# A change to a kernel

A Trainium2 kernel in raw Bass. Each change is traced through the code before it is run; then its result is given, and at the end why.

## The inputs

From the reference program:

~~~python
D_MODEL = 1024
BATCH = 1
SEQ = 512
DEPTH = 1
HEAD_DIM = 64
ROPE_DIM = HEAD_DIM // 4
ROPE_THETA = 500000.0
DIFF_HEADS = 4
DIFF_V_DIM = 2 * HEAD_DIM
NSA_HEADS = 8
NSA_KV_HEADS = 2
NSA_GROUP = NSA_HEADS // NSA_KV_HEADS
N_BRANCH = 3
CMP_BLOCK = 32
CMP_STRIDE = 16
CMP_HIDDEN = 4 * HEAD_DIM
SEL_BLOCK = 64
SEL_TOP_N = 16
WINDOW = 512
D_FF = 2816
Q_BLOCK = 128
SEL_Q_CHUNK = 64
MIX_WIDTH = DIFF_HEADS * DIFF_V_DIM + NSA_HEADS * HEAD_DIM
IN_SIZES = (DIFF_HEADS * 2 * HEAD_DIM, DIFF_HEADS * 2 * HEAD_DIM, DIFF_HEADS * DIFF_V_DIM,
            NSA_HEADS * HEAD_DIM) + (NSA_KV_HEADS * HEAD_DIM,) * 6 + (NSA_HEADS * N_BRANCH,)
IN_WIDTH = sum(IN_SIZES)
EPS = 1e-6
NEG_INF = -1e30
FORCE_SCORE = 1e9
DEPTH_2 = 2
N_MEM = 256
MIX_WIDTH_2 = D_MODEL
MEM_HEADS = 4
MEM_WIDTH = MEM_HEADS * HEAD_DIM
MAIN_WIDTH = MIX_WIDTH_2 - MEM_WIDTH
SB_HEADS = MAIN_WIDTH // HEAD_DIM
CONV_WIDTH = 3
D_FF_2 = -(-8 * D_MODEL // (3 * 256)) * 256
N_A_LAYERS = DEPTH_2 // 2
def setup_inputs(seed=0):
    out = dict(first_inputs(seed))
    for name, value in second_inputs(seed + 1).items():
        if name != "x":
            out[name + "_2"] = value
    return out
def setup_inputs(seed=0):
    import zlib
    import numpy as np
    out = dict(_drawn_inputs(seed))
    spreads = {}
    factors = {'lambda_k1': 8.0,
     'lambda_q2': 8.0,
     'cmp_pe_k': 8.0,
     'mix_norm_2': 3.147,
     'kv_norm_2': 37.273,
     'ffn_norm_2': 4.401,
     'mem_norm_2': 8.0,
     'final_norm_2': 8.23}
    for name, (base, spread) in spreads.items():
        noise = np.random.default_rng([zlib.crc32(name.encode()), seed]).standard_normal(out[name].shape)
        drawn = base * np.exp(spread * noise) if base else spread * noise
        out[name] = jnp.asarray(drawn.astype(out[name].dtype))
    for name, factor in factors.items():
        out[name] = (out[name] * factor).astype(out[name].dtype)
    return out
~~~

## The kernel

This version passes the check below. Parts that the changes do not touch are left out, as marked.

~~~python
from contextlib import ExitStack
import numpy as np
import concourse.bass as bass
from concourse import mybir
P = 128
S = 512
NT = S // P
D = 1024
KC = D // P
FF = 2816
FC = FF // P
M = 256
DH = 64
# ... lines 14 to 16 left out
NCMP = 31
# ... lines 18 to 20 left out
RING = 4
LOADS = RING // 2
PARTS = [("gu0", 2 * FC), ("down0", FC), ("mem0", 4),
         ("proj1", 31), ("out1", 8), ("gu1", 2 * FC), ("down1", FC), ("mem1", 4),
# ... lines 25 to 28 left out
for _name, _n in PARTS:
    U0[_name] = _u
    _u += _n
NUNITS = _u
NLOAD = -(-NUNITS // RING) * RING
GAINS = ["mem", "ff1_pre", "ff1_post", "mix_pre", "mix_post", "ff2_pre", "ff2_post",
         "mixA", "ffnA", "kv", "mixB", "ffnB", "final"]
GCOL = {g: KC * i for i, g in enumerate(GAINS)}
# ... lines 37 to 42 left out
K_ONE, K_NEG, K_TRI, K_ID, K_COS, K_SIN, K_ROW = 0, 128, 256, 384, 512, 1024, 1536
NCONST = K_ROW + 32
B_ID, B_CAUSAL, B_STRICT, B_CMP = 0, 128, 256, 384
NCONSTB = B_CMP + NT * 32
# ... lines 47 to 59 stand in the diff
              + [x for j in range(4) for x in (("dk", j), ("w1k", j))] + [("ks", 0), ("kw", 0), ("dq", 0), ("dq", 1), ("w1v", 0), ("dq", 2), ("w1v", 1), ("dq", 3), ("w1v", 2),
                 ("nq", 0), ("w1v", 3), ("nq", 1), ("nq", 2), ("nq", 3)]),
    "mem1": [("mk", 2), ("mk", 3), ("mv", 2), ("mv", 3)],
    "projA": [("qa", 0), ("qa", 1)] + [x for c in range(6) for x in (("cg", c), ("cu", c), ("cb", c))],
# ... lines 64 to 68 left out
def bank_of(part, n, t):
    slot = n + (len(PROJ["projB"]) if part == "kv" else 0)
    if part not in MEM_BESIDE or slot < 4:
        return dict(slot=slot, bank=n % 4, free=t - 3 if n >= 4 else 0, after=False)
    if part == "kv" and slot >= 16:
        return dict(slot=slot, bank=slot - (14 if slot < 18 else 12), free=0, after=True)
    if slot >= 18:
        return dict(slot=slot, bank=slot - 16, free=0, after=True)
    return dict(slot=slot, bank=slot % 2, free=t - 3 if slot < 6 else t - 1, after=False)
def mem_event(part, slot):
    slots = MEM_SLOTS[MEM_BESIDE[part]] if part in MEM_BESIDE else ()
    return slots.index(slot) if slot in slots else None
OUT_ORDER = {"out1": tuple(range(KC)), "outA": (0, 1, 2, 3, 4, 6, 7, 5), "outB": (6, 7, 0, 1, 2, 3, 4, 5)}
# ... lines 82 to 87 left out
for _part, _units in PROJ.items():
    JOBS[_part] = []
    _n = 0
# ... lines 91 to 148 left out
def number_quads():
    plans, s, q, e, o = {}, 0, 0, 0, 0
    for part in ("mix1", "mixA", "mixB"):
        plans[part] = attention_quads(part)
        for x in plans[part]:
            x["q"], x["e"], x["o"] = q, e, o
            for m, y in enumerate(x["members"]):
# ... lines 156 to 163 left out
ATT, NSTEP = number_quads()
EVENTS = {part: attention_events(qs) for part, qs in ATT.items()}
QUADS = [x for part in ("mix1", "mixA", "mixB") for x in ATT[part]]
# ... lines 167 to 172 stand in the diff
Y_ORDER = {"down0": (5, 6, 7, 0, 1, 2, 3, 4), "down1": (5, 6, 7, 0, 1, 2, 3, 4)}
XBANK = (0, 1, 2, 3, 4, 7, 5, 6)
LASTX = (0, 0, KC - 1, KC - 1)
SIDE = {"ff1": 2, "proj1": 2, "ff2": 3, "projA": 2, "ffnA": 2, "projB": 2, "kv": 2, "ffnB": 2}
SSQ_AT = {"ff1": 3, "proj1": 3, "ff2": 4, "projA": 3, "ffnA": 3, "projB": 3, "ffnB": 3}
# ... lines 178 to 181 left out
def program(nc, xT, memT, wstream, small, consts, constsb, out):
    F, R, BF = mybir.dt.float32, mybir.dt.float32r, mybir.dt.bfloat16
    ALU, ACT, AX = mybir.AluOpType, mybir.ActivationFunctionType, mybir.AxisListType
    ctx = ExitStack()
    with ctx:
        def sb(name, shape, dt=F):
            return ctx.enter_context(nc.sbuf_tensor(name, shape, dt))
        def sem(name):
            return ctx.enter_context(nc.semaphore(name))
        X = sb("X", [P, KC, S])
        XH = sb("XH", [P, KC, S], R)
        XL = sb("XL", [P, KC, S], R)
        W = sb("WORK", [P, FC, S])
        RAW = sb("RAW", [P, RING, D])
        WH = sb("WH", [P, RING, KC, P], R)
        WL = sb("WL", [P, RING, KC, P], R)
        HH = sb("HH", [P, 2, S], R)
        HL = sb("HL", [P, 2, S], R)
        RSTD = sb("RSTD", [P, S])
        LNV = sb("LNV", [P, S])
        SQ = sb("SQ", [P, 2, S])
# ... lines 203 to 207 left out
        PT = sb("PT", [P, 2, S])
        CST = sb("CST", [P, NCONST])
        CSB = sb("CSB", [P, NCONSTB], BF)
# ... lines 211 to 218 left out
        HID = sb("HID", [P, 2, 2, 2 * NCMP])
        KCT = sb("KCT", [P, 32])
        VC = sb("VC", [32, P])
        EPSB = sb("EPSB", [P, 1])
        RSTDM = sb("RSTDM", [P, M])
        LT = sb("LT", [P, 2, S])
        PS = ctx.enter_context(nc.psum_tensor("PS", [P, 8, S], F))
        Q = W
# ... lines 227 to 235 left out
        BH = HH[:, :, :].rearrange("p a b -> p (a b)")[:, 0:16 * 2 * NCMP].rearrange("p (l n) -> p l n", l=16)
        BL = HL[:, :, :].rearrange("p a b -> p (a b)")[:, 0:16 * 2 * NCMP].rearrange("p (l n) -> p l n", l=16)
        BT = PT[:, :, :].rearrange("p a b -> p (a b)")[:, 0:16 * 2 * NCMP]
        ONES, NEGS, TRI = CST[:, K_ONE:K_ONE + P], CST[:, K_NEG:K_NEG + P], CST[:, K_TRI:K_TRI + P]
        IDF = CST[:, K_ID:K_ID + P]
# ... lines 241 to 247 left out
        IDB = CSB[:, B_ID:B_ID + P]
        def split_x(stage, k, cols=S):
# ... lines 250 to 253 left out
        def gain(name, k):
            return SM[:, GCOL[name] + k:GCOL[name] + k + 1]
# ... lines 256 to 268 left out
        sq_ready = sem("sq_ready")
        sq_added = sem("sq_added")
        ssq_done = sem("ssq_done")
        ln_done = sem("ln_done")
        rstd_ready = sem("rstd_ready")
# ... lines 274 to 287 left out
        y_scaled = sem("y_scaled")
# ... lines 289 to 310 left out
        conv_done = sem("conv_done")
        sb_qk, sb_clip, sb_exp, sb_ln = sem("sb_qk"), sem("sb_clip"), sem("sb_exp"), sem("sb_ln")
        sb_l, sb_hi, sb_lo = sem("sb_l"), sem("sb_hi"), sem("sb_lo")
        sb_tri, sb_a, sb_pv, sb_o = sem("sb_tri"), sem("sb_a"), sem("sb_pv"), sem("sb_o")
        sums_ready = sem("sums_ready")
        out_ready, stored = sem("out_ready"), sem("stored")
        def sb_cols(t, width):
            at = (t // 8 % 2) * (P, 2 * P, 0, 0)[t % 8 // 2]
            return slice(at, at + width)
        SBSTEPS = [(2 * c + r, j) for c in range(6) for j in range(NT - 1, -1, -1) for r in range(2)]
        def y_wait(eng, part, k):
            if part.startswith("out"):
                eng.wait_ge(unit_done, U0[part] + k + 1)
                return
            n = Y_ORDER[part].index(k) if part in Y_ORDER else k
# ... lines 326 to 329 left out
        def x_wait(eng, part, k):
            own = X_ON_DVE[part]
            a = sum(len(X_ON_DVE[p]) for p in POSTS[:POSTS.index(part)])
            if k in own:
                eng.wait_ge(xd_ready, a + own.index(k) + 1)
            else:
                eng.wait_ge(xp_ready, KC * POSTS.index(part) - a + k + 1 - sum(n < k for n in own))
# ... lines 337 to 342 left out
        def _(sp):
            def load_x(j):
                sp.dma_start(X[:, 2 * j:2 * j + 2, :].rearrange("p a b -> p (a b)"),
                             xT[:, 2 * j * S:(2 * j + 2) * S]).then_inc(x_in[j], 16)
            sp.dma_start(SM[:, :], small).then_inc(small_in, 16)
            sp.dma_start(RAW[:, 0, :], wstream[0][:, 0:D]).then_inc(first_in, 16)
            load_x(0)
            sp.dma_start(RAW[:, 1, :], wstream[0][:, D:2 * D]).then_inc(loaded[0], 16)
# ... lines 351 to 353 left out
            sp.dma_start(CST[:, :], consts).then_inc(consts_in, 16)
            for s in range(1, LOADS):
                sp.dma_start(RAW[:, 2 * s:2 * s + 2, :].rearrange("p a b -> p (a b)"),
                             wstream[s]).then_inc(loaded[s], 16)
            sp.dma_start(CSB_IN, constsb).then_inc(consts_in, 16)
            with sp.Fori(1, NLOAD // RING) as i:
                for s in range(LOADS):
                    sp.wait_ge(split_ready, i * RING + (2 * s + 2 - RING))
                    sp.dma_start(RAW[:, 2 * s:2 * s + 2, :].rearrange("p a b -> p (a b)"),
                                 wstream[bass.ds(i * LOADS + s, 1)].rearrange("o p n -> (o p) n")
                                 ).then_inc(loaded[s], 16)
            for k in range(KC):
                sp.wait_ge(out_ready, k + 1)
                sp.dma_start(out[:, k, :], W[:, k, :]).then_inc(stored, 16)
            sp.wait_ge(stored, 16 * KC)
        @block.gpsimd
        def _(pool):
            def split_unit(v, i=None):
                s = v % RING
# ... lines 373 to 388 left out
            def update_x(part):
                for k in range(KC):
                    if k in X_ON_DVE[part]:
                        continue
                    pool.wait_ge(y_scaled, KC * POSTS.index(part) + k + 1)
                    pool.tensor_tensor(X[:, k, :], X[:, k, :], TMP[:, k % 2, :],
                                       ALU.add).then_inc(xp_ready, 1)
            def low_softplus(a, b):
                for t, (h, j) in list(enumerate(SBSTEPS))[a:b]:
# ... lines 398 to 402 left out
            split_units(0, U0["gu1"] + POOL_X_AT)
            update_x("out1")
            split_units(U0["gu1"] + POOL_X_AT, U0["outB"] + 2)
            low_softplus(0, 8)
            split_units(U0["outB"] + 2, U0["outB"] + RING)
            low_softplus(8, len(SBSTEPS))
            split_units(U0["outB"] + RING, NLOAD)
        @block.scalar
        def _(act):
            def round_unit(v, i=None):
                if v >= NLOAD:
                    return
                n = 16 * (v // RING + 1)
# ... lines 416 to 419 left out
                act.activation(WH[:, v % RING, :, :].rearrange("p a b -> p (a b)"), RAW[:, v % RING, :],
                               ACT.Copy).then_inc(hi_done, 1)
# ... lines 422 to 425 left out
            def round_x(src, gain_name, ready, chunks=range(KC)):
                for k in chunks:
                    ready(k)
                    act.activation(split_x(gain_name, k)[0], src(k), ACT.Copy, scale=gain(gain_name, k)
                                   ).then_inc(xh_ready, 1)
            def squares(name, src, n, ready=None, after=None):
                for k in range(n):
                    if ready:
                        ready(k)
                    if k >= 2:
                        act.wait_ge(sq_added, ADD0[name] + max(k - 2, 1))
                    act.activation(SQ[:, k % 2, :], src(k), ACT.Square).then_inc(sq_ready, 1)
                    if after:
                        after(k)
            def rstd(name, n, bank, dst=None, cols=S):
                act.wait_ge(ssq_done, NIDX[name] + 1)
                ln = LNV[:, :] if dst is None else dst
                act.activation(ln, PS[:, bank, 0:cols], ACT.Ln, bias=EPSB[:, 0:1],
                               scale=1.0 / (n * P)).then_inc(ln_done, 1)
                act.wait_ge(ln_done, NIDX[name] + 1)
                act.activation(RSTD[:, :] if dst is None else dst, ln, ACT.Exp,
                               scale=-0.5).then_inc(rstd_ready, 1)
            def rstd_mem():
                rstd("mem", KC, 6, RSTDM[:, :], M)
            def mem_split(l, n):
# ... lines 451 to 453 left out
                elif 2 <= n < 6:
                    act.wait_ge(mem_in, 16 * (l + 1))
                    for k in (2 * n - 4, 2 * n - 3):
                        act.activation(split_x("mem", k)[0], mem_piece(k), ACT.Copy, scale=gain("mem", k)
# ... lines 458 to 464 stand in the diff
                    if k == KC - 1 and before_last:
                        before_last()
                    ready(k)
# ... lines 468 to 474 stand in the diff
            def pre_norm_mem(name, part, mem):
                n = KC * POSTS_MEM.index(mem)
                def copy_back(k):
                    act.wait_ge(xn_ready, KC * XN["proj1" if mem == "mem0" else "projA"] + k + 1)
                    act.activation(X[:, k, :], PS[:, XBANK[k], :], ACT.Copy).then_inc(xc_done, 1)
                for k in range(KC):
                    if k == 0:
                        refill(mem, 1, 0)
                    if k == 2:
                        refill(mem, 1, 1)
# ... lines 485 to 487 left out
                    act.activation(XH[:, k, :], PS[:, XBANK[k], :], ACT.Copy, scale=gain(name, k)
# ... lines 489 to 491 left out
                    if k in (4, 5):
                        refill(mem, 1, k - 2)
                copy_back(KC - 1)
                squares(name, lambda k: X[:, k, :], KC, lambda k: act.wait_ge(xc_done, n + k + 1))
# ... lines 496 to 498 left out
            def post_norm(name, part):
                def ready(k):
# ... lines 501 to 507 left out
            def post_norm_mem(name, part):
                order = Y_ORDER[part]
                def after(n):
                    if order[n] in YC:
                        act.activation(YC[order[n]], PS[:, order[n], :], ACT.Copy).then_inc(y_copied, 1)
                squares(name, lambda n: PS[:, order[n], :], KC, lambda n: y_wait(act, part, order[n]), after)
# ... lines 514 to 518 left out
            def round_o(chunks, ready):
                for k in chunks:
                    ready(k)
                    act.activation(XH[:, k, :], W[:, k, :], ACT.Copy).then_inc(xh_ready, 1)
            def x_updated(stage):
                return lambda k: act.wait_ge(x_ready, KC * XU[stage] + k + 1)
            def x_normed(part):
                return lambda k: x_wait(act, part, k)
            def xh_left(part, stage):
                def ready(k):
                    n = OUT_ORDER[part].index(k)
                    if n < KC - 1:
                        act.wait_ge(xh_used, (KC - 1) * XH_USERS.index(part) + n + 1)
# ... lines 532 to 535 left out
            def gate_up(l):
                u0 = U0[f"gu{l}"]
                def step(f, slot, i=None):
# ... lines 539 to 546 left out
                    act.activation(SQ[:, slot, :], TMP[:, slot, :], ACT.Silu).then_inc(silu_done, 1)
# ... lines 548 to 555 left out
                for k in range(2):
                    act.wait_ge(h_ready, FC * l + k + 1)
                    act.activation(HH[:, k, :], W[:, k, :], ACT.Copy).then_inc(hk_hi, 1)
                step(FC - 2, 0)
                step(FC - 1, 1)
            def down(l):
# ... lines 562 to 564 left out
                act.activation(XH[:, LASTX[l], :], W[:, FC - 1, :], ACT.Copy).then_inc(last_hi, 1)
# ... lines 566 to 580 left out
            def refill(part, n, off=0):
                for u in range(U0[part] + off, U0[part] + off + n):
                    unit(u)
                    round_unit(u + RING)
# ... lines 585 to 661 left out
            def round_b(kv):
                act.wait_ge(b_tmp, 16 * (kv + 1))
                act.activation(HH[:, :, :].rearrange("p a b -> p (a b)")[:, 0:32 * NCMP], BT,
                               ACT.Copy).then_inc(b_hi, 1)
# ... lines 666 to 669 left out
            def raw_hidden():
                act.activation(Y0[0:2 * NCMP, 0:256], PS[0:2 * NCMP, 6, 0:256], ACT.Copy).then_inc(hid_raw, 1)
            def sb_exp_ln(t):
                e = ESLOT[t % 4][:, 0:S - SBSTEPS[t][1] * P]
                act.wait_ge(sb_clip, t + 1)
                act.activation(e, e, ACT.Exp).then_inc(sb_exp, 1)
                act.wait_ge(sb_exp, t + 1)
                act.activation(e, e, ACT.Ln, bias=1.0).then_inc(sb_ln, 1)
# ... lines 678 to 714 left out
            def next_input(part, closed):
                if part == "projA":
                    chunks = OUT_ORDER["outA"][6:7] if closed else OUT_ORDER["outA"][0:6]
                elif part == "projB":
                    chunks = (KC - 1,) if closed else range(KC - 1)
                else:
                    return
                for k in chunks:
                    if k < KC - 1:
                        act.wait_ge(xh_used, (KC - 1) * XH_USERS.index(part) + k + 1)
                    if part == "projB":
                        act.activation(XH[:, k, :], X[:, k, :], ACT.Copy, scale=gain("kv", k)).then_inc(xh_ready, 1)
                    else:
# ... lines 728 to 731 left out
                        act.activation(XH[:, k, :], W[:, k, :], ACT.Copy).then_inc(xh_ready, 1)
# ... lines 733 to 738 left out
            round_x(lambda k: X[:, k, :], "ff1_pre", x_loaded, range(2))
            round_unit(1)
            pre_norm("ff1_pre", x_loaded, chunks=range(2, KC), middle=lambda: (round_unit(2), round_unit(3)))
            act.wait_ge(lam_sum, 1)
            act.activation(LAM[:, 2:4], PS[:, 6, 0:2], ACT.Exp).then_inc(lam_exp, 1)
            act.activation(SUMS[:, :, :].rearrange("p a b -> p (a b)"), CST[:, K_NEG:K_NEG + 2 * P],
                           ACT.Copy).then_inc(sums_ready, 1)
# ... lines 746 to 752 left out
            act.wait_ge(cmp_done, 1)
            act.activation(KCT[:, 0:NCMP], PS[:, 6, 0:NCMP], ACT.Copy).then_inc(cmp_taken, 1)
            act.activation(VC[0:NCMP, :], PS[0:NCMP, 7, 0:P], ACT.Copy).then_inc(cmp_taken, 1)
# ... lines 756 to 762 stand in the diff
            post_norm_mem("ff2_post", "down1")
            pre_norm_mem("mixA", "down1", "mem1")
            project("projA")
            round_o((5,), lambda k: act.wait_ge(conv_done, k + 1))
            refill("outA", KC - 1)
            pre_norm("ffnA", xh_left("outA", "mixA"))
# ... lines 769 to 771 left out
            pre_norm("mixB", x_updated("ffnA"), lambda: refill("down2", 2, FC - 2))
# ... lines 773 to 775 left out
            def sb_weights(t):
# ... lines 777 to 780 left out
                act.activation(ASLOT[t % 4][:, 0:w], PS[:, t % SBANKS, 0:w], ACT.Exp).then_inc(sb_a, 1)
# ... lines 782 to 786 left out
            round_o(OUT_ORDER["outB"], lambda k: act.wait_ge(sb_o, k + 1) if k < 6 else
                    act.wait_ge(o_taken, 10 + k - 5))
            refill("outB", KC - 1)
            pre_norm("ffnB", xh_left("outB", "mixB"))
            gate_up(3)
            down(3)
            tables()
            squares("final", lambda k: X[:, k, :], KC, x_updated("ffnB"))
            refill("down3", 2, FC - 2)
            rstd("final", KC, 0)
        @block.tensor
        def _(pe):
            def three(o, wh, wl, xh, xl, start, stop):
                pe.matmul(o, wh, xh, start=start, stop=False)
                pe.matmul(o, wh, xl, start=False, stop=False)
                return pe.matmul(o, wl, xh, start=False, stop=stop)
            def have(u, i=None):
                pe.wait_ge(split_ready, u + 1 if i is None else i * RING + (u + 1))
            def features(u, bank, stage, cols=S, first=False, i=None, release=False):
                have(u, i)
                for k in range(KC):
                    if first:
                        pe.wait_ge(xn_ready, KC * XN[stage] + k + 1)
                    mm = three(PS[:, bank, 0:cols], WH[:, u % RING, k, :], WL[:, u % RING, k, :],
                               *split_x(stage, k, cols), k == 0, k == KC - 1)
                    if release and k < KC - 1:
                        mm.then_inc(xh_used, 1)
                mm.then_inc(unit_done, 1)
            def side_by_side(units, stage, alone=0, join=0, copied=None):
                steps = [(k, units[0]) for k in range(alone)] + [(k, x) for x in units[1:] for k in range(alone)]
                steps += [(k, x) for k in range(alone, KC) for x in units]
                for n, (k, (u, bank)) in enumerate(steps):
                    if k == 0 or n == 0:
                        if (u, bank) == units[0] and not alone:
                            for v, _ in units:
                                have(v)
                        elif alone:
                            have(u)
                    if k == 0 and join and (u, bank) == units[1]:
                        pe.wait_ge(taken, join)
                    if k == 0 and stage == "ff2" and bank == 2:
                        pe.wait_ge(y_scaled, KC * POSTS.index("out1") + 3)
                    if k == 0 and copied is not None:
                        pe.wait_ge(xc_done, copied + bank + 1)
                    if (u, bank) == units[0]:
                        pe.wait_ge(xn_ready, KC * XN[stage] + k + 1)
                    mm = three(PS[:, bank, :], WH[:, u % RING, k, :], WL[:, u % RING, k, :],
                               *split_x(stage, k), k == 0, k == KC - 1)
                    if k == KC - 1:
                        mm.then_inc(unit_done, 1)
            def mem_units(part, norm):
                copied = 3 * POSTS_MEM.index(part)
                if part == "mem0":
                    pe.wait_ge(y_copied, 2)
                    pe.wait_ge(mem_sum, 1)
                    pe.matmul(PS[:, 6, 0:M], ONES, MEM_ACC, start=True, stop=True).then_inc(ssq_done, 1)
                for j, x in enumerate(JOBS[part]):
# ... lines 844 to 849 left out
                    if j == 2 and part == "mem0":
                        pe.wait_ge(ln_done, NIDX["mem"] + 1)
                    for k in range(KC):
                        mm = three(PS[:, 5 + j // 2, (j % 2) * M:(j % 2 + 1) * M], WH[:, u % RING, k, :],
# ... lines 854 to 857 left out
                    mm.then_inc(unit_done, 1)
            def ssq(name, bank):
                if name.startswith("sub"):
# ... lines 861 to 873 stand in the diff
                u0 = U0[f"gu{l}"]
                n = SIDE[stage]
                side_by_side([(u0 + j, j) for j in range(n)], stage, 2 if stage == "ff1" else 0)
                for j in range(n, 4):
                    if j == SSQ_AT[stage]:
# ... lines 879 to 881 left out
                        if l == 0:
                            pe.wait_ge(lam_prod, 1)
                            pe.matmul(PS[:, 6, 0:2], ONES, LAM[:, 0:2], start=True, stop=True).then_inc(lam_sum, 1)
# ... lines 885 to 897 left out
            def down(l):
                u0 = U0[f"down{l}"]
                def step(k, order=range(KC), i=None):
# ... lines 901 to 904 left out
                    for c in order:
                        if k == 0 and c == 0:
                            pe.wait_ge(gu_free, FC * (l + 1))
                        mm = three(PS[:, c, :], WH[:, u % RING, c, :], WL[:, u % RING, c, :],
                                   HH[:, k % 2, :], HL[:, k % 2, :], k == 0, False)
                    mm.then_inc(unit_done, 1)
# ... lines 911 to 920 left out
                for c in range(KC + LAG_C):
                    for k, n in ((FC - 2, c), (FC - 1, c - LAG_C)):
# ... lines 923 to 933 left out
                        mm = three(PS[:, bank, :], WH[:, (u0 + k) % RING, bank, :],
                                   WL[:, (u0 + k) % RING, bank, :], hi, lo, False, k == FC - 1)
                        if n == KC - 1:
                            mm.then_inc(unit_done, 1)
                        elif k == FC - 1:
                            mm.then_inc(y_done, 1)
            def flip(x):
# ... lines 941 to 947 left out
                for t in range(2 if x["kind"] == "mv" else NT):
                    mm = pe.transpose(PS[:, flip_bank(x), t * P:(t + 1) * P], turned_in[:, t * P:(t + 1) * P], IDF)
                mm.then_inc(flipped, 1)
            def compress(x):
                kv, t, u = int(x["kind"] == "w1v"), x["j"], x["u"]
                have(u)
                if t == 0:
# ... lines 955 to 957 left out
                    else:
                        pe.wait_ge(rstd_ready, NIDX["mix_pre"] + 1)
                for n in range(4):
# ... lines 961 to 966 left out
                    mm = pe.matmul(o, BH[:, l, :], wl, start=False, stop=l == 15)
                mm.then_inc(unit_done, 1)
            def hidden_turned(kv):
                pe.wait_ge(hid_raw, kv + 1)
                for hc in range(2):
                    mm = pe.transpose(PS[:, 7, hc * DH:hc * DH + 2 * NCMP],
# ... lines 973 to 986 left out
            def sb_tail(t):
# ... lines 988 to 991 left out
                for n in range(NT - j):
                    col, width, m = n * P, w - n * P, SUMS[:, 1 if n == 0 else 0, :]
                    for part in (XH, XL):
                        mm = pe.matmul(bank[:, col:w], m, part[:, (t - 2 * n) % 8, sb_cols(t - 2 * n, width)], start=False,
# ... lines 996 to 1072 left out
            def two_scores(part, ys):
# ... lines 1074 to 1078 left out
                for y in ys:
# ... lines 1080 to 1089 left out
                    mm = pe.matmul(PS[:, score_bank(y), 0:n], Q[r, c, i * P:(i + 1) * P], k, start=True,
# ... lines 1091 to 1095 left out
                for y in ys:
                    i = y["tile"]
                    if kind == "cmp":
                        mm = pe.matmul(PS[:, y["s"] % 4, 0:n], IDB, CSB[:, B_CMP + 32 * i:B_CMP + 32 * i + n],
                                       start=False, stop=True)
                    else:
                        mm = pe.matmul(PS[:, y["s"] % 4, n - P:n], IDB, CSB[:, B_CAUSAL:B_CAUSAL + P],
# ... lines 1103 to 1115 left out
            def transposes(x, b):
# ... lines 1117 to 1121 left out
                for y in x["members"]:
# ... lines 1123 to 1129 left out
                    mm = pe.transpose(PS[0:kp, 4 + e % 2, n * P:(n + 1) * P], src[:, b * P:b * P + kp], IDF)
                mm.then_inc(tr_done, 1)
            def values(part, x, b):
# ... lines 1133 to 1137 left out
                if x["o"] == 5:
                    pe.wait_ge(ln_done, NIDX["sub3"] + 1)
# ... lines 1140 to 1148 left out
                for g in range(2):
# ... lines 1150 to 1159 left out
                    mm = pe.matmul(o, v, PT[0:kp, e % 2, g * w:(g + 1) * w], start=start, stop=stop,
                                   skip_group_check=True)
                mm.then_inc(pv_done, 1)
            def attention(part):
                events, turns = EVENTS[part]
                for k in range(len(events) + 4):
# ... lines 1166 to 1171 left out
                    if part == "mix1" and k < len(events) and events[k]["last"] and 1 <= events[k]["t"] - SUB_AT <= 4:
                        h = events[k]["t"] - SUB_AT - 1
                        pe.wait_ge(o_taken, 4)
                        if h:
                            pe.wait_ge(ln_done, NIDX["sub0"] + h)
# ... lines 1177 to 1185 left out
            def output(part, stage):
                order = OUT_ORDER[part]
                for units in ((0, 1), (2,), (3,), (4,), (5,), (6,), (7,)):
                    for j in units:
                        have(U0[part] + j)
                    for n, k in enumerate(order):
# ... lines 1192 to 1194 left out
                        for j in units:
                            u = U0[part] + j
                            mm = three(PS[:, j, :], WH[:, u % RING, k, :], WL[:, u % RING, k, :],
                                       XH[:, k, :], XL[:, k, :], n == 0, n == KC - 1)
                            if n == KC - 1:
                                mm.then_inc(unit_done, 1)
                            elif part != "out1" and j == KC - 1:
                                mm.then_inc(xh_used, 1)
# ... lines 1203 to 1213 left out
            for g in range(NG):
                n = slice(g * NCMP, (g + 1) * NCMP)
                for hc in range(2):
                    mm = pe.matmul(PS[0:NCMP, 7, g * DH:(g + 1) * DH], HID[:, 1, hc, n], w2[:, 1, hc, :],
                                   start=hc == 0, stop=hc == 1)
            mm.then_inc(cmp_done, 1)
            pe.wait_ge(turned, FLIPS[JOBS["proj1"][8]["f"]]["c"])
            pe.wait_ge(masks_ready, 1)
# ... lines 1222 to 1227 stand in the diff
            project("projA", "projA", "mixA")
            output("outA", "outA")
            gate_up(2, "ffnA")
# ... lines 1231 to 1251 left out
            gate_up(3, "ffnB")
            down(3)
            ssq("final", 0)
        @block.vector
        def _(dve):
# ... lines 1257 to 1261 left out
            def low(stage, name, k, src):
                dve.wait_ge(xh_ready, KC * XN[stage] + k + 1)
                hi, lo = split_x(stage, k)
                dve.scalar_tensor_tensor(lo, src, gain(name, k), hi.bitcast(F),
# ... lines 1266 to 1272 stand in the diff
                        dve.wait_ge(sq_added, ADD0[name] + k - 1)
                    dve.tensor_tensor(ACC[:, :], SQ[:, 0, :] if k == 1 else ACC[:, :],
                                      SQ[:, k % 2, :], ALU.add).then_inc(sq_added, 1)
            def low_o(stage, chunks):
                for k in chunks:
                    dve.wait_ge(xh_ready, KC * XN[stage] + OUT_ORDER[stage].index(k) + 1)
                    dve.tensor_tensor(XL[:, k, :], W[:, k, :], XH[:, k, :].bitcast(F),
                                      ALU.subtract).then_inc(xn_ready, 1)
            def gate_up(l):
                u0 = U0[f"gu{l}"]
                dve.wait_ge(rstd_ready, NIDX[PRE[l]] + 1)
                def step(f, i=None):
# ... lines 1285 to 1290 left out
                    dve.tensor_tensor(TMP[:, s, :], RSTD[:, :], PS[:, bank, :], ALU.mult).then_inc(g_scaled, 1)
                    dve.wait_ge(unit_done, u + 1)
                    dve.tensor_tensor(Y0[:, :], RSTD[:, :], PS[:, bank + 1, :], ALU.mult).then_inc(gu_free, 1)
                    dve.wait_ge(gu_free, n)
                    dve.wait_ge(silu_done, n)
                    dve.tensor_tensor(h, SQ[:, s, :], Y0[:, :], ALU.mult).then_inc(h_ready, 1)
# ... lines 1297 to 1332 left out
            def post(name, part, stage, nxt):
# ... lines 1334 to 1336 left out
                dve.wait_ge(rstd_ready, NIDX[name] + 1)
                n = KC * POSTS.index(part)
                for k in range(KC + 2):
                    if k < KC:
                        if k >= 2:
                            x_wait(dve, part, k - 2)
                        dve.scalar_tensor_tensor(TMP[:, k % 2, :], PS[:, k, :] if k else Y0[:, :], gain(name, k),
                                                 RSTD[:, :], ALU.mult, ALU.mult).then_inc(y_scaled, 1)
                        if k in X_ON_DVE[part]:
# ... lines 1346 to 1352 stand in the diff
                add_squares(name)
                dve.wait_ge(rstd_ready, NIDX[name] + 1)
                n = KC * POSTS.index(part)
                for k in range(KC + 1):
                    if k < KC:
                        y, bank = PS[:, k, :], PS[:, XBANK[k], :]
                        if k in YC:
                            dve.wait_ge(y_copied, 3 * POSTS_MEM.index(mem) + k - 4)
                            y = YC[k]
                        dve.scalar_tensor_tensor(bank, y, gain(name, k), RSTD[:, :],
                                                 ALU.mult, ALU.mult).then_inc(y_scaled, 1)
                        dve.wait_ge(y_scaled, n + k + 1)
                        dve.tensor_tensor(bank, X[:, k, :], bank, ALU.add).then_inc(xd_ready, 1)
# ... lines 1366 to 1371 left out
            def take_mem(x, j, last):
                dve.wait_ge(rstd_ready, NIDX["mem"] + 1)
                dve.wait_ge(unit_done, last["u"] + 1)
                dst = MK[:, x["j"] // 2, x["j"] % 2, :] if x["kind"] == "mk" else MEM_V[x["j"] % 2]
                dve.tensor_tensor(dst, RSTDM[:, :], PS[:, 5 + j // 2, (j % 2) * M:(j % 2 + 1) * M],
                                  ALU.mult).then_inc(taken, 1)
            def add_y(part, stage, nxt):
                for k in range(KC + 1):
                    if k < KC:
                        y_wait(dve, part, k)
                        dve.tensor_tensor(X[:, k, :], X[:, k, :], PS[:, k, :], ALU.add).then_inc(x_ready, 1)
# ... lines 1383 to 1412 left out
            def conv_take(x, bank):
                c, rs = x["j"], RSTD[:, :]
                dst = {"cg": W[:, 12 + c % 2, :], "cu": TMP[:, 0, :], "cb": TMP[:, 1, :]}[x["kind"]]
                dve.tensor_tensor(dst, rs, bank, ALU.mult).then_inc(taken, 1)
            def conv(x):
# ... lines 1418 to 1428 left out
                elif x["kind"] == "cb":
                    dve.wait_ge(taken, x["t"] + 1)
                    dve.tensor_tensor(W[:, c, :], TMP[:, 0, :], TMP[:, 1, :], ALU.mult).then_inc(conv_done, 1)
# ... lines 1432 to 1547 left out
            def scale(y):
# ... lines 1549 to 1598 left out
            def low_tile(n):
                i = TILE_ORDER[n]
                dve.wait_ge(xh_ready, KC * XN["out1"] + 4 + n + 1)
                dve.tensor_tensor(XL[:, 4:8, i * P:(i + 1) * P], W[:, 4:8, i * P:(i + 1) * P],
                                  XH[:, 4:8, i * P:(i + 1) * P].bitcast(F), ALU.subtract).then_inc(xn_ready, 1)
            def finish_heads(t):
# ... lines 1605 to 1608 left out
                if 0 <= h < 4:
                    dve.wait_ge(rstd_ready, NIDX[f"sub{h}"] + 1)
                    chain(dve.scalar_tensor_tensor(W[:, h, :], W[:, h, :], SM[:, C_SUB:C_SUB + 1], RSTD[:, :],
                                                   ALU.mult, ALU.mult))
                    dve.tensor_scalar(W[:, h, :], W[:, h, :], 1.0 - LAMBDA_INIT, None,
                                      ALU.mult).then_inc(sub_ready, 1)
                if t - 4 in TILE_END:
                    low_tile(TILE_END[t - 4])
            dve.memset(EPSB[:, :], EPS).then_inc(eps_set, 1)
            dve.wait_ge(small_in, 16)
            dve.tensor_tensor(LAM[:, 0:2], SM[:, C_LAM:C_LAM + 2], SM[:, C_LAM + 2:C_LAM + 4],
                              ALU.mult).then_inc(lam_prod, 1)
# ... lines 1621 to 1627 left out
            dve.tensor_copy(CSB[:, :], CSB_IN).then_inc(masks_ready, 1)
# ... lines 1629 to 1638 left out
            chain(dve.tensor_tensor(g0, g0, CST[:, K_ROW:K_ROW + 32].rearrange("p (t h) -> p t h", t=NT),
                                    ALU.mult))
            attention("mix1")
            low_tile(NT - 1)
            post("mix_post", "out1", "ff2", "ff2_pre")
# ... lines 1644 to 1659 left out
            add_y("outB", "ffnB", "ffnB")
            gate_up(3)
            down(3)
            add_y("down3", None, "final")
            dve.wait_ge(rstd_ready, NIDX["final"] + 1)
            for k in range(KC):
                dve.scalar_tensor_tensor(W[:, k, :], X[:, k, :], gain("final", k), RSTD[:, :],
                                         ALU.mult, ALU.mult).then_inc(out_ready, 1)
PRE = ["ff1_pre", "ff2_pre", "ffnA", "ffnB"]
POSTS = ["down0", "out1", "down1"]
POSTS_MEM = ["mem0", "mem1"]
MEM_BY = {"proj1": "mem0", "projA": "mem1"}
def column_units(w):
    n = w.shape[1] // P
# ... lines 1674 to 1768 left out
~~~

## The check

Each version is built for the chip and then run in the instruction-level simulator with its race detector on. The run must end, and the outputs must be finite and agree with the reference within bounds. A version can fail by a data race, a semaphore race, a deadlock, NaN or inf, wrong values, a read of memory that it has not written, or a refusal by the build. The simulator fills memory that was never written with NaN and refuses most reads of bytes that still belong to an earlier tile.

## Change 1, to the kernel above

~~~diff
--- before.py
+++ after.py
@@ -47,13 +47,13 @@
 NORMS = [("ff1_pre", KC), ("mem", 0), ("ff1_post", KC), ("mix_pre", KC),
          ("sub0", 1), ("sub1", 1), ("sub2", 1), ("sub3", 1), ("mix_post", KC), ("ff2_pre", KC),
          ("ff2_post", KC), ("mixA", KC), ("ffnA", KC), ("mixB", KC), ("ffnB", KC), ("final", KC)]
-LAST_ALONE = ("mix_post", "final")
+LAST_ALONE = {"mix_post": 1, "final": 2}
 NIDX, SQ0, ADD0 = {}, {}, {}
 _q = _a = 0
 for _i, (_name, _n) in enumerate(NORMS):
     NIDX[_name], SQ0[_name], ADD0[_name] = _i, _q, _a
     _q += _n
-    _a += max(_n - 1, 0) - (_name in LAST_ALONE)
+    _a += max(_n - 1, 0) - LAST_ALONE.get(_name, 0)
 PROJ = {
     "mem0": [("mk", 0), ("mk", 1), ("mv", 0), ("mv", 1)],
     "proj1": ([("kc", 0), ("vc", 0)] + [("dv", j) for j in range(4)] + [("vs", 0), ("vw", 0), ("gl", 0)]
@@ -167,6 +167,7 @@
 SUB_AT = 6
 TILE_END = {t: n for n, t in enumerate(t for t, x in enumerate(ATT["mix1"]) if x["end"] and t >= 4)}
 LAG_C = 2
+WARM = 12
 HID_TURN = [("kw", 0), ("nq", 2)]
 POOL_X_AT = 3
 X_ON_DVE = {"down0": tuple(range(KC)), "out1": (0,), "down1": tuple(range(KC))}
@@ -458,7 +459,7 @@
                                        ).then_inc(xh_ready, 1)
                 elif n == 6 and l == 0:
                     act.activation(MEM_SQ, MEM_IN, ACT.Square).then_inc(mem_sq, 1)
-            def pre_norm(name, ready, before_last=None, chunks=range(KC), middle=None, late=None, after=None):
+            def pre_norm(name, ready, before_last=None, chunks=range(KC), middle=None, late=None):
                 def x(k):
                     return X[:, k, :]
                 def wait(k):
@@ -468,7 +469,7 @@
                 round_x(x, name, wait, chunks)
                 if middle:
                     middle()
-                squares(name, x, KC, after=after)
+                squares(name, x, KC)
                 if late:
                     late()
                 rstd(name, KC, 7)
@@ -756,7 +757,7 @@
             attention("mix1")
             split_tile(NT - 1)
             post_norm("mix_post", "out1")
-            pre_norm("ff2_pre", x_normed("out1"), after=lambda k: refill("gu1", 1, k // 2) if k in (1, 3) else None)
+            pre_norm("ff2_pre", x_normed("out1"), late=lambda: refill("gu1", 2))
             gate_up(1)
             down(1)
             tables()
@@ -861,13 +862,14 @@
                     pe.wait_ge(sq_ready, SQ0[name] + 1)
                     src = SQ[:, 0, :]
                 else:
-                    pe.wait_ge(sq_added, ADD0[name] + KC - 1 - (name in LAST_ALONE))
+                    pe.wait_ge(sq_added, ADD0[name] + KC - 1 - LAST_ALONE.get(name, 0))
                     src = ACC[:, :]
                 if name in LAST_ALONE:
                     pe.matmul(PS[:, bank, :], ONES, src, start=True, stop=False)
-                    pe.wait_ge(sq_ready, SQ0[name] + KC)
-                    pe.matmul(PS[:, bank, :], ONES, SQ[:, (KC - 1) % 2, :], start=False,
-                              stop=True).then_inc(ssq_done, 1)
+                    for k in range(KC - LAST_ALONE[name], KC):
+                        pe.wait_ge(sq_ready, SQ0[name] + k + 1)
+                        mm = pe.matmul(PS[:, bank, :], ONES, SQ[:, k % 2, :], start=False, stop=k == KC - 1)
+                    mm.then_inc(ssq_done, 1)
                     return
                 pe.matmul(PS[:, bank, :], ONES, src, start=True, stop=True).then_inc(ssq_done, 1)
             def gate_up(l, stage):
@@ -1222,6 +1224,9 @@
             attention("mix1")
             output("out1", "out1")
             ssq("mix_post", 0)
+            pe.wait_ge(ln_done, NIDX["mix_post"] + 1)
+            for _ in range(WARM):
+                pe.matmul(PS[:, 0, :], IDB, CSB[:, 0:S], start=True, stop=True)
             gate_up(1, "ff2")
             down(1)
             mem_units("mem1", "ff2_post")
@@ -1266,7 +1271,7 @@
                                          ALU.mult, ALU.subtract).then_inc(xn_ready, 1)
             def add_squares(name, chunks=range(1, KC)):
                 for k in chunks:
-                    if k == KC - 1 and name in LAST_ALONE:
+                    if k >= KC - LAST_ALONE.get(name, 0):
                         continue
                     dve.wait_ge(sq_ready, SQ0[name] + k + 1)
                     if k >= 2:
@@ -1346,7 +1351,7 @@
                             dve.wait_ge(y_scaled, n + k + 1)
                             dve.tensor_tensor(X[:, k, :], X[:, k, :], TMP[:, k % 2, :],
                                               ALU.add).then_inc(xd_ready, 1)
-                    if k == 1 or k >= 3:
+                    if k == 0 or k >= 3:
                         low(stage, nxt, max(k - 2, 0), X[:, max(k - 2, 0), :])
                 add_squares(nxt)
             def post_mem(name, part, stage, nxt, mem):
~~~

### Trace

1. Hunks in order.
 - `LAST_ALONE` becomes a dict, `mix_post` 1 and `final` 2. It feeds the running total `_a` and so `ADD0`, the thresholds on `sq_added`.
 - `WARM = 12` is a new constant.
 - `pre_norm` loses `after`, and its `squares` call loses it too.
 - The `ff2_pre` call replaces two mid-squares refills of `gu1` with `late=lambda: refill("gu1", 2)`. This touches WH slots and `unit_done`.
 - PE `ssq`: the wait on `sq_added` and a loop over the lone SQ slots, ending in `ssq_done`.
 - PE main: a wait on `ln_done`, then 12 matmuls of `IDB` with `CSB[:, 0:S]` into bank 0.
 - DVE `add_squares` skips the last `LAST_ALONE` chunks.
 - DVE `post`: `low(..., 0)` moves from trip k=1 to trip k=0. It touches XL chunk 0, `xh_ready` and `xn_ready`.

2. Sum counts. For `mix_post` the loop is `range(7, 8)`: one matmul on `SQ[:, 1, :]` after `sq_ready` SQ0+8, `stop` true, as before. For `final`, DVE adds k=1..5, five increments. ACT squares at k=2 waits ADD0+1, at k=6 ADD0+4, at k=7 ADD0+5, and five exist. Slot 0 is rewritten at k=6 only after add k=4, and slot 1 at k=7 only after add k=5. PE waits ADD0+5, then reads slot 0 at `sq_ready` SQ0+7 and slot 1 at SQ0+8. Chunk 0 enters ACC at k=1. All eight squares are counted once. `final` stands last in `NORMS`, so no later `ADD0` shifts.

3. Are the lone slots overwritten early? After `mix_post`, ACT's `rstd` waits on `ssq_done`, and `ff2_pre` squares come later. After `final`, the printed ACT code writes no more SQ. `mm.then_inc(ssq_done, 1)` sits on the last matmul, and matmuls finish in program order by the Trainium skill's TensorE page.

4. Late refill. `refill("gu1", 2)` follows all eight squares and precedes `rstd(name, KC, 7)`. Could ACT wait on a unit that PE cannot finish? Units 0 and 1 of `gu1` end in `side_by_side` at k=7, which needs `xn_ready` for eight chunks. Those need `xh_ready`, and `round_x` issued all of it before the squares. They do not need the `ff2_pre` sum: `SSQ_AT["ff2"]` is 4, behind the side-by-side group. The order of rounded units is unchanged (U0+4, then U0+5). The old form also required both units before `rstd`, and earlier. No cycle appears in the printed lines; the bodies of `unit` and `round_unit` are partly left out.

5. Is `after` still passed to `pre_norm` elsewhere? Every printed call lacks it. The `mix_pre` call lies in left-out lines. `squares` keeps its own `after` for `post_norm_mem`.

6. Warm matmuls, operands. `CSB` is BF of width NCONSTB = 384 + 4*32 = 512 = S, so `CSB[:, 0:S]` fits exactly. `IDB` is BF, [128, 128]. The output is 512 fp32, one bank. `dve.tensor_copy(CSB[:, :], CSB_IN)` writes all columns and increments `masks_ready`; PE has `pe.wait_ge(masks_ready, 1)` before `attention("mix1")`. The bytes are written and the wait precedes them.

7. Warm matmuls, bank 0. Its last use is the `mix_post` sum, read by ACT's `Ln`, which increments `ln_done`. PE waits for NIDX["mix_post"]+1, so the Ln has finished. DVE takes k=0 from `Y0[:, :]`, not from bank 0. Each warm matmul has `start=True`, and `gate_up(1)` opens bank 0 with `start=True` too, so the junk is dropped. This bank is safe.

8. Moved `low`, for a cycle. Trip k=0 on DVE: scale chunk 0 into TMP slot 0 (`y_scaled` n+1), wait for it, add into X chunk 0 (`xd_ready`, since `X_ON_DVE["out1"]` is (0,)), then `low(stage, nxt, 0, ...)`, which waits on `xh_ready` KC*XN+1. ACT's `x_normed("out1")` for k=0 needs only that `xd_ready`. ACT rounds chunk 0, and `low` goes on. No deadlock. Lows by trip: k=0 gives 0; k=3..9 give 1..7. Each chunk is done once and in order.

9. What did the old position order? `xn_ready` for chunk 0 now fires in trip 0, before DVE issues trip 1's `dve.scalar_tensor_tensor(TMP[:, k % 2, :], PS[:, k, :] ...)`, which reads bank 1. In the old code `low` came in trip 1 behind that read, and DVE is a strict FIFO queue. Does PE rely on this?
 - `gate_up(1, "ff2")` calls `side_by_side` with units (u0,0), (u0+1,1), (u0+2,2), `alone` = 0, `join` = 0, `copied` = None.
 - Step (k=0, bank 0): `have` for three units, then `pe.wait_ge(xn_ready, KC * XN[stage] + 1)`, then three matmuls into bank 0.
 - Step (k=0, bank 1): the `units[0]` conditions are false, `alone` is 0, `join` is 0, the bank is not 2, `copied` is None. There is no wait. Three matmuls follow, the first with `start=True`, into bank 1.
 - Step (k=0, bank 2): waits `y_scaled` KC*1 + 3 = 11, which covers the reads of banks 1 and 2, but only after bank 1 has been written.

10. Could something earlier close bank 1? Required is `y_scaled` >= 10. PE's waits before are `ln_done` for `mix_post` (before any scaling starts), `split_ready` for units U0["gu1"]..+2, and `xn_ready`. Pool splits those three units in `split_units(0, U0["gu1"] + POOL_X_AT)`, ahead of `update_x("out1")`, so `split_ready` carries no `y_scaled`. `xn_ready` + 1 carries trip 0 only. The warm matmuls touch bank 0 alone and add delay, not order. Nothing orders the bank 1 write with DVE's read.

11. Consequence. The write of bank 1 by PE and the read of `PS[:, 1, :]` by DVE share bank and all quadrants. The Trainium skill's PSUM page makes two engines on one bank and quadrant at once a collision error with wrong data. Three matmuls of 512 columns separate PE from bank 1, while DVE goes straight to its read, so the accesses may overlap or merely come close; either way no semaphore orders them.

12. Banks 3 and up. Unit 3 comes after `side_by_side`. Its low for k=7 sits in DVE trip 9, behind all scalings, so bank 3 and later are safe. Bank 7 for the `ff2_pre` sum likewise.

13. Weighing. Sum counts, refill, warm-up operands and bank 0 all close. One fault stays open on every schedule: bank 1 has no edge from DVE's trip 1 to PE's second unit. It is met at the start of `gate_up(1, "ff2")`, and the race detector should report a PSUM data race there before outputs are compared.

Verdict before the run: it fails with a data race (chance of passing: 4 in 100).

### Result

The version failed with a data race.

~~~text
PsumBankConflict: PSUM bank conflict (core 0): PE WRITE(PS) and the earlier DVE READ(PS) both use PSUM bank 1, partitions 0-31, and nothing orders them: the earlier instruction is DVE instruction #568 and engine PE is only synchronized with DVE instructions through #567.
Prior Instruction I-11097 : DVE TensorScalarPtr out=[dt.float32@TMP_set+512:[[1024, 128], [1, 512]]] in=[dt.float32@PS_set+512:[[4096, 128], [1, 512]], dt.float32@SM_set+33:[[415, 128], [1, 1]], dt.float32@RSTD_set:[[512, 128], [1, 512]]] op0=AluOpType.mult reverse0=False op1=AluOpType.mult reverse1=False apply_transpose=False is_tensor_scalar_addr=False is_scalar_tensor_tensor=True is_tensor_tensor_scan=False negate_second_output=False  update:S[y_scaled]++1
Current Instruction I-5720 :  PE Matmult out=[dt.float32@PS_set+512:[[4096, 128], [1, 512]]] in=[dt.float32r@XH_set:[[4096, 128], [1, 512]], dt.float32r@WH_set+2048:[[4096, 128], [1, 128]]] start_tensor_calc=True stop_tensor_calc=False tile_size=(128, 128) tile_position=(0, 0) 
~~~

## Trying a fix

Step 9 found this. The message's PE instruction, I-5720, is the `start` matmul into bank 1; DVE #568, I-11097, is the scaling of chunk 1 with `gain` column 33. PE needs `y_scaled` at 10 there, and only bank 2 has such a wait, at 11.

~~~diff
--- before.py
+++ after.py
@@ -826,6 +826,6 @@
                     if k == 0 and join and (u, bank) == units[1]:
                         pe.wait_ge(taken, join)
-                    if k == 0 and stage == "ff2" and bank == 2:
-                        pe.wait_ge(y_scaled, KC * POSTS.index("out1") + 3)
+                    if k == 0 and stage == "ff2" and bank in (1, 2):
+                        pe.wait_ge(y_scaled, KC * POSTS.index("out1") + bank + 1)
                     if k == 0 and copied is not None:
                         pe.wait_ge(xc_done, copied + bank + 1)
~~~

Bank 1 now waits for `y_scaled` 10 and bank 2 still for 11, so each opening matmul follows DVE's read of its bank. Trip 1 scales chunk 1 without waiting for anything from `gate_up`, so no cycle arises. All these increments come from DVE in order, so the extra wait brings no semaphore race. Bank 3 and later stay behind the last `low`. What remains is a second fault in the late refill or the `final` sum, which the stop may have hidden. Chance of passing: 90 in 100.

The patched version passed the check.

The run confirms that a wait for `y_scaled` at 10 before bank 1 closes the reported race; the patched version was not run on a chip. The patch cures the fault and keeps the early `low`. It gives up only the overlap of bank 1's first matmuls with the scaling of chunk 1. The refill and the two-chunk `final` sum passed along with it, but no run tested either alone.

## Why change 1 failed

The deciding rule is in the message and on the Trainium skill's PSUM page: two engines may not use one bank and quadrant at once. Before the change, `low` for chunk 0 stood behind the bank 1 read on DVE's queue, so `xn_ready` covered that read. A chip would be exposed to `PSUM_COLLISION` and wrong reads whenever the two accesses overlap.

The trace in hindsight. Step 9 decided it by walking k=0 through banks 0, 1 and 2, and step 10 closed the other routes by asking for a count of 10 on `y_scaled`. Both hold. Step 4 rests partly on the left-out bodies of `unit` and `round_unit`, step 5 on the left-out `mix_pre` call, and step 10 on the left-out body of `split_unit`. The trace named no second fault, and none showed.

To carry over. When a semaphore increment is moved earlier on its engine's queue, list each instruction that it no longer stands behind, and check that every consumer which relied on it for their order is still ordered after them in some other way, bank by bank where PSUM is reused.
